# A change to a kernel

A Trainium2 kernel in raw Bass. Each change is traced through the code before it is run; then its result is given, and at the end why.

## The inputs

From the reference program:

~~~python
D_MODEL = 1024
BATCH = 1
SEQ = 512
DEPTH = 2
CHUNK = 64
N_MIXERS = 4
HEAD_DIM = 64
ROT_DIM = HEAD_DIM // 4
ROPE_THETA = 500000.0
NORM_EPS = 1e-6
QBLK = 128
NEG_INF = -1e30
A_HEADS = D_MODEL // HEAD_DIM
A_KV_HEADS = 4
WINDOW = 128
WIN_CHUNKS = WINDOW // CHUNK
B_HEADS = D_MODEL // (2 * HEAD_DIM)
C_HEADS = D_MODEL // HEAD_DIM
C_LOOKBACK = 8
MAX_REL = 256
D_HEADS = D_MODEL // HEAD_DIM
D_KV_HEADS = 4
IDX_HEADS = 8
IDX_DIM = 64
TOPK_MAX = 256
D_FF = 2816
CONV_W = 3
A_IN = (A_HEADS + 2 * A_KV_HEADS) * HEAD_DIM
B_IN = 3 * B_HEADS * 2 * HEAD_DIM
C_IN = 3 * C_HEADS * HEAD_DIM
D_IN = (D_HEADS + 2 * D_KV_HEADS) * HEAD_DIM + IDX_HEADS * IDX_DIM + IDX_DIM + IDX_HEADS
kernel_name = 'hybrid_chunk_causal_interleaved_trunk'
_drawn_inputs = setup_inputs
def setup_inputs(seed: int = 0) -> dict:
    key = jax.random.key(seed)
    ks = iter(jax.random.split(key, 32))
    f32 = jnp.float32
    def w(shape, fan_in):
        return jax.random.normal(next(ks), shape, f32) * fan_in ** -0.5
    def gain(shape):
        return 1.0 + 0.02 * jax.random.normal(next(ks), shape, f32)
    def small(shape, sc):
        return sc * jax.random.normal(next(ks), shape, f32)
    na, nb, nc, nd = (_n_layers_of(i) for i in range(N_MIXERS))
    x = jax.random.normal(next(ks), (BATCH, SEQ, D_MODEL), f32)
    offset = jax.random.randint(next(ks), (BATCH, 1), 0, 4096, dtype=jnp.int32)
    positions = (offset + jnp.arange(SEQ, dtype=jnp.int32)[None, :]).astype(jnp.int32)
    return {
        'x': x,
        'positions': positions,
        'attn_norm': gain((DEPTH, D_MODEL)),
        'ffn_norm': gain((DEPTH, D_MODEL)),
        'ffn_w_up': w((DEPTH, D_MODEL, 2 * D_FF), D_MODEL),
        'ffn_conv_w': w((DEPTH, CONV_W, D_FF), CONV_W),
        'ffn_conv_b': small((DEPTH, D_FF), 0.02),
        'ffn_w_down': w((DEPTH, D_FF, D_MODEL), D_FF),
        'a_w_in': w((na, D_MODEL, A_IN), D_MODEL),
        'a_sinks': small((na, A_HEADS), 0.5),
        'a_w_out': w((na, A_HEADS * HEAD_DIM, D_MODEL), A_HEADS * HEAD_DIM),
        'b_w_in': w((nb, D_MODEL, B_IN), D_MODEL),
        'b_lam_q1': small((nb, HEAD_DIM), 0.1),
        'b_lam_k1': small((nb, HEAD_DIM), 0.1),
        'b_lam_q2': small((nb, HEAD_DIM), 0.1),
        'b_lam_k2': small((nb, HEAD_DIM), 0.1),
        'b_subln': gain((nb, 2 * HEAD_DIM)),
        'b_w_out': w((nb, B_HEADS * 2 * HEAD_DIM, D_MODEL), B_HEADS * 2 * HEAD_DIM),
        'c_w_in': w((nc, D_MODEL, C_IN), D_MODEL),
        'c_rel_bias': small((nc, C_HEADS, 2 * MAX_REL + 1), 0.1),
        'c_w_out': w((nc, C_HEADS * HEAD_DIM, D_MODEL), C_HEADS * HEAD_DIM),
        'd_w_in': w((nd, D_MODEL, D_IN), D_MODEL),
        'd_idx_knorm': gain((nd, IDX_DIM)),
        'd_w_out': w((nd, D_HEADS * HEAD_DIM, D_MODEL), D_HEADS * HEAD_DIM),
        'final_norm': gain((D_MODEL,)),
    }
def setup_inputs(seed=0):
    import zlib
    import numpy as np
    out = dict(_drawn_inputs(seed))
    spreads = {}
    factors = {'attn_norm': 2.726,
     'ffn_conv_b': 3.625,
     'a_sinks': 64.0,
     'b_lam_q2': 190.151,
     'b_subln': 49.122,
     'final_norm': 23.215}
    for name, (base, spread) in spreads.items():
        noise = np.random.default_rng([zlib.crc32(name.encode()), seed]).standard_normal(out[name].shape)
        drawn = base * np.exp(spread * noise) if base else spread * noise
        out[name] = __import__('jax').numpy.asarray(drawn.astype(out[name].dtype))
    for name, factor in factors.items():
        out[name] = (out[name] * factor).astype(out[name].dtype)
    return out
~~~

## The kernel

This version passes the check below. Parts that the changes do not touch are left out, as marked.

~~~python
from contextlib import ExitStack
from itertools import chain
import math
import concourse.bass as bass
from concourse import mybir
P = 128
T = 512
NT = T // P
D = 1024
KC = D // P
HD = 64
UW = 384
# ... lines 13 to 16 left out
NEG = -1e30
SCALE = HD ** -0.5
THETA, ROT = 500000.0, HD // 4
HALF = ROT // 2
LAMBDA_INIT = 0.8 - 0.6 * math.exp(-0.3 * 1)
TWO_PI_PARTS = (6.28125, 0.0019350051879882812, 3.019916050561733e-07)
# ... lines 23 to 35 stand in the diff
    _landed += 16 * _dmas * (_n // 2)
    _parts += _cut * _n
ORDER = list(PHASES)
PER_UNIT_B = 3 + 4 * 4
R_CONVW, R_CONVB, R_ATTN, R_FFN, R_SUBLN, R_ALL = 0, 66, 88, 96, 104, 105
CONSTS = 1 + HALF + 4 + 10
# ... lines 42 to 49 left out
class Chain:
    def __init__(self, eng, sem):
        self.eng, self.sem, self.base, self.k = eng, sem, 0, 0
    def link(self, ins):
        ins.then_inc(self.sem, 1)
        self.k += 1
        self.eng.wait_ge(self.sem, self.base + self.k)
# ... lines 57 to 65 left out
def trunk(nc, x, positions, attn_norm, ffn_norm, ffn_w_up, ffn_conv_w, ffn_conv_b, ffn_w_down,
# ... lines 67 to 69 left out
    with ctx:
# ... lines 71 to 75 left out
        ones_d = sb("ones_d", [P, P])
# ... lines 77 to 83 left out
        w_hi = sb("w_hi", [P, 2, KC * UW], F32R)
        w_lo = sb("w_lo", [P, 2, KC * UW], F32R)
        xT = sb("xT", [P, KC, T])
        raw = sb("raw", [P, 2, KC * UW])
        htmp = sb("htmp", [P, 2, T])
        sq = sb("sq", [P, 2, T])
        rstd = sb("rstd", [P, T])
        vecs = sb("vecs", [P, 240])
        vecT = vecs[:, 0:2 * R_ALL].rearrange("p (l r) -> p l r", l=2)
        rstd_tok, lam_s = vecs[:, 2 * R_ALL:2 * R_ALL + 4], vecs[:, 2 * R_ALL + 4:2 * R_ALL + 8]
        eps, neglam, gainB = (vecs[:, 2 * R_ALL + i:2 * R_ALL + i + 1] for i in (8, 9, 10))
        nsink = sb("nsink", [P, UA * 4])
# ... lines 96 to 104 left out
        with ExitStack() as st:
            ot_hi = sb("ot_hi", [P, KC, T], F32R, st)
            ot_lo = sb("ot_lo", [P, KC, T], F32R, st)
            qk = sb("qk", [P, NT, UW], F32, st)
# ... lines 109 to 124 left out
        with ExitStack() as st:
            x_tok = sb("x_tok", [P, NT, D], F32, st)
# ... lines 127 to 133 left out
            ang = sb("ang", [P, NT, HALF], F32, st)
            turns = sb("turns", [P, NT, HALF], F32, st)
            angneg = sb("angneg", [P, NT, HALF], F32, st)
            lam = sb("lam", [P, 4, HD], F32, st)
            sink_in = sb("sink_in", [P, UA * 4], F32, st)
# ... lines 139 to 146 stand in the diff
        vec_landed = sem("vec_landed")
        sink_landed = sem("sink_landed")
        lam_landed = sem("lam_landed")
        pos_landed = sem("pos_landed")
        raw_landed = [sem("raw_landed0"), sem("raw_landed1")]
        hi_done = sem("hi_done")
        lo_done = sem("lo_done")
# ... lines 154 to 166 left out
        x_ready = sem("x_ready")
# ... lines 168 to 177 left out
        vlo_done = sem("vlo_done")
# ... lines 179 to 185 left out
        plo_done = sem("plo_done")
        s_done = sem("s_done")
        nb_done = sem("nb_done")
        exp_done = sem("exp_done")
# ... lines 190 to 195 left out
        oln_done = sem("oln_done")
        orstd_done = sem("orstd_done")
        otmp_done = sem("otmp_done")
        oproj_done = sem("oproj_done")
# ... lines 200 to 217 left out
        def qk_bank(u, c):
            return (TB, 2, 3)[c] if isinstance(u, int) and u == 0 else TB
        def pj(u, t):
            return t if isinstance(u, int) and u == 0 else PJ[t % 2]
        def values(kind, dst, s, t, bank):
            src = ps[:, bank, 2 * P:UW]
# ... lines 224 to 232 left out
        def outputs_a(dst, u, t, e):
            rows = slice(e * HD, (e + 1) * HD)
            src = ps[:, OBK, :].rearrange("p (j e c q) -> p e c j q", j=2, e=2, c=2)
# ... lines 236 to 243 left out
        def shifted(kept, tensor, u, half):
            rows = slice(half * HD, (half + 1) * HD)
# ... lines 246 to 248 left out
            return tensor[:, 0:2, :].rearrange("p c t -> p (c t)").rearrange("p (g c q) -> p g c q", g=2 * NT, c=2)
        block = ctx.enter_context(nc.Block())
        def first(ph):
            return PHASES[ph][0]
        def n_blocks(ph):
# ... lines 254 to 261 stand in the diff
            n = parts(ph)
            return i * n + (PHASES[ph][6] + (n if c is None else c + 1))
        def turn_of(ph, i, c):
            return (c + 2) % 4 if ph == "attnB" and isinstance(i, int) and i == 0 else c
        UNIT0 = {"A": 0, "B": UA}
        QFILLS = {"A": 3, "B": 2}
        FILL0 = {"A": 0, "B": UA * 3}
        NORM = {"A": 0, "F0": 1, "B": 2, "F1": 3}
        PHASE = {"A": "attnA", "B": "attnB"}
        def fill_no(kind, u, c):
            return u * QFILLS[kind] + (FILL0[kind] + c + 1)
        def tile_no(kind, u, t):
            return u * NT + (NT * UNIT0[kind] + t + 1)
        def layer(ph):
            return 0 if first(ph) < first("attnB") else 1
        def wait_used(eng, ph, i):
            l = layer(ph)
# ... lines 279 to 285 stand in the diff
                eng.wait_ge(down_done, KC * (l + 1))
            else:
                eng.wait_ge(down_used, i + ((FB - 1) * l + 1))
        @block.sync
        def _(sp):
            xv = x.rearrange("b (t p) d -> p (b t) d", p=P)
            sp.dma_start(pos_i[:, :], positions.rearrange("b (t p) -> (b t) p", p=P))\
              .then_inc(pos_landed, 16)
            sp.dma_start(grow[:, :], attn_norm[0].rearrange("(k p) -> k p", p=P))\
              .then_inc(gain_landed, 16)
            for t in range(NT):
                sp.dma_start(x_tok[:, t, :], xv[:, t, :]).then_inc(x_landed[t], 16)
            def load_attn(ph, s, i, chunks, signal):
                w, qw, kvw = (a_w_in, 256, 64) if ph == "attnA" else (b_w_in, P, P)
                wv = w[0].rearrange("(k p) n -> p k n", p=P)
                rv = raw[:, s, :].rearrange("p (k n) -> p k n", k=KC)
                sp.dma_start(rv[:, chunks, 0:qw], wv[:, chunks, bass.ds(i * qw, qw)]).then_inc(signal, 16)
                for side in range(2):
                    at = qw + side * kvw
                    sp.dma_start(rv[:, chunks, at:at + kvw],
                                 wv[:, chunks, bass.ds(i * kvw + (D if side == 0 else v_at(ph)), kvw)])\
                      .then_inc(signal, 16)
            def load(ph, s, turn, wait):
                i = 2 * turn + s
                if wait == "own":
                    sp.wait_ge(lo_done, part_done(ph, i - 2))
                elif wait == "before":
                    q = ORDER[ORDER.index(ph) - 1]
                    sp.wait_ge(lo_done, part_done(q, n_blocks(q) - 2 + s))
                if ph[:4] == "attn":
                    load_attn(ph, s, i, slice(0, KC), raw_landed[s])
# ... lines 317 to 324 stand in the diff
                    rv = raw[:, s, 0:cols(ph)].rearrange("p (k g n) -> p k g n", k=KC, g=2)
                    for g in range(2):
                        sp.dma_start(rv[:, :, g, :], wv[:, :, bass.ds(i * P + g * F, P)])\
                          .then_inc(raw_landed[s], 16)
                else:
                    wv = ffn_w_down[int(ph[4])].rearrange("(f p) n -> p f n", p=P)
                    sp.dma_start(raw[:, s, 0:D], wv[:, bass.ds(i, 1), :])\
                      .then_inc(raw_landed[s], 16)
            def v_at(ph):
                return D + 256 if ph == "attnA" else 2 * D
            def vectors(l):
                n = CONVW * FB
                sp.dma_start(vrow[R_CONVW:R_CONVW + n, l, :],
                             ffn_conv_w[l].rearrange("c (f p) -> (c f) p", p=P)).then_inc(vec_landed, 16)
                sp.dma_start(vrow[R_CONVB:R_CONVB + FB, l, :],
                             ffn_conv_b[l].rearrange("(f p) -> f p", p=P)).then_inc(vec_landed, 16)
                sp.dma_start(vrow[R_ATTN:R_ATTN + KC, l, :],
                             attn_norm[l].rearrange("(f p) -> f p", p=P)).then_inc(vec_landed, 16)
                sp.dma_start(vrow[R_FFN:R_FFN + KC, l, :],
                             ffn_norm[l].rearrange("(f p) -> f p", p=P)).then_inc(vec_landed, 16)
            load_attn("attnA", 0, 0, slice(0, KC // 2), half_landed)
            load_attn("attnA", 0, 0, slice(KC // 2, KC), raw_landed[0])
            load("attnA", 1, 0, None)
            vectors(0)
            vectors(1)
            sp.dma_start(vrow[R_SUBLN:R_SUBLN + 1, 1, :], b_subln).then_inc(vec_landed, 16)
            sp.dma_start(sink_in[:, :], a_sinks.partition_broadcast(P)).then_inc(sink_landed, 16)
            for i, v in enumerate((b_lam_q1, b_lam_k1, b_lam_q2, b_lam_k2)):
                sp.dma_start(lam[:, i, :], v.partition_broadcast(P)).then_inc(lam_landed, 16)
            for ph in ORDER:
# ... lines 355 to 357 left out
                if ph == "up1":
                    sp.wait_ge(olo_done, NT * UA + UB)
                    sp.dma_start(gain_end.rearrange("p a b -> p (a b)"), final_norm.partition_broadcast(P))\
# ... lines 361 to 364 left out
                else:
                    with sp.Fori(1, n_blocks(ph) // 2) as r:
# ... lines 367 to 369 left out
            half = D // 2
            for b in range(2 * NT):
                sp.wait_ge(y_out, b + 1)
                at = slice(b % 2 * half, (b % 2 + 1) * half)
                sp.dma_start(ov[:, b // 2, at], x_tok[:, b // 2, at]).then_inc(stored, 16)
            sp.wait_ge(stored, 16 * 2 * NT)
        @block.gpsimd
        def _(pool):
# ... lines 378 to 383 left out
            pool.memset(ones_d[:, :], 1.0 / D).then_inc(const_done, 1)
            pool.memset(eps[:, :], EPS).then_inc(const_done, 1)
# ... lines 386 to 395 left out
            def low(ph, s, i):
                n = cols(ph) // parts(ph)
                for c in range(parts(ph)):
                    at = slice(c * n, (c + 1) * n)
                    pool.wait_ge(hi_done, part_done(ph, i, c))
                    pool.tensor_tensor(w_lo[:, s, at], raw[:, s, at], w_hi[:, s, at].bitcast(F32),
                                       ALU.subtract).then_inc(lo_done, 1)
# ... lines 403 to 405 left out
        def _(pe):
            def hi_lo(out_, a_hi, a_lo, b_hi, b_lo, start, stop):
                pe.matmul(out_, a_lo, b_hi, start=start, stop=False)
                pe.matmul(out_, a_hi, b_lo, start=False, stop=False)
                return pe.matmul(out_, a_hi, b_hi, start=False, stop=stop)
# ... lines 411 to 430 left out
            def mean_square(norm):
                pe.wait_ge(ss_done, KC * norm)
                pe.matmul(ps[:, TB, :], ones_d[:, :], ssacc[:, :], start=True, stop=True)\
                  .then_inc(ms_done, 1)
            def mean_square_tok(norm):
                pe.wait_ge(ss_done, KC * norm)
# ... lines 437 to 440 left out
            def projection(kind, u, s, tiles):
                ph = PHASE[kind]
                wh = w_hi[:, s, :].rearrange("p (k n) -> p k n", k=KC)
                wl = w_lo[:, s, :].rearrange("p (k n) -> p k n", k=KC)
# ... lines 445 to 451 left out
                for t, kc in order:
                    tok = slice(t * P, (t + 1) * P)
                    if kc == 0 and not first_unit:
                        unit1 = isinstance(u, int) and u == 1 and t < 2
                        pe.wait_ge(vlo_done, tile0 + (t - NT + 1 if unit1 else t - 1))
                    if t == 0 and kc % 2 == 0:
                        pe.wait_ge(lo_done, part_done(ph, u, turn_of(ph, u, kc // 2)))
                    if first_unit and t == 0:
                        pe.wait_ge(hlo_done, KC * NORM[kind] + kc + 1)
# ... lines 461 to 475 left out
            def fill_qk(kind, u, c):
                if c == 0:
                    pe.wait_ge(rope_done, u + (UNIT0[kind] + 1))
                    if kind == "B" and not (isinstance(u, int) and u < 2):
                        pe.wait_ge(oln_done, u - 1)
# ... lines 481 to 505 left out
            def scores_a(u, t):
                if t == 0:
                    pe.wait_ge(tlo_done, fill_no("A", u, 2))
                if NT * u + t >= 2:
                    pe.wait_ge(plo_done, tile_no("A", u, t - 2))
                for j in range(2):
                    g = 2 * t + j
                    for m, (a, b) in enumerate(((qt_lo, qt_hi), (qt_hi, qt_lo), (qt_hi, qt_hi))):
                        for e in range(2):
                            rows = slice(e * HD, (e + 1) * HD)
# ... lines 516 to 518 left out
                    if t == 0 and j == 0:
                        for e in range(2):
                            rows = slice(e * HD, (e + 1) * HD)
# ... lines 522 to 524 left out
            def probs_a(u, t):
                pe.wait_ge(p_done, tile_no("A", u, t))
                transposes(s_bank(t), (0, 2, 1, 3), [prob[:, t % 2, k * P:(k + 1) * P] for k in range(4)])\
                    .then_inc(ptr_done, 1)
            def values_a(u, t):
                pe.wait_ge(plo_done, tile_no("A", u, t))
                if NT * u + t:
                    pe.wait_ge(olo_done, NT * u + t)
                if t == 0:
                    pe.wait_ge(vlo_done, NT * (u + 1))
# ... lines 535 to 537 left out
                for j in range(2):
                    q = slice(j * 2 * P, (j + 1) * 2 * P)
# ... lines 540 to 543 left out
                    ins = hi_lo(ps[:, OBK, q], vh, vl, pt_hi[:, 0, q], pt_lo[:, 0, q], start=True, stop=True)
                ins.then_inc(pv_done, 1)
            def unit_a(u):
                more = u + 1 < UA
                if u + 2 < UA:
                    ahead = projection("A", u + 2, u % 2, (0, 1))
# ... lines 550 to 560 stand in the diff
                scores_a(u, 2)
                run(slabs, n[1])
                probs_a(u, 1)
                run(slabs, n[2])
                values_a(u, 1)
                scores_a(u, 3)
# ... lines 567 to 587 left out
            def scores_b(u, t):
                if t == 0:
                    pe.wait_ge(tlo_done, fill_no("B", u, 1))
                pe.wait_ge(plo_done, tile_no("B", u, t - 2))
                q = slice(t * P, (t + 1) * P)
                n = (t + 1) * P
                for m, (a, b) in enumerate(((qt_lo, qt_hi), (qt_hi, qt_lo), (qt_hi, qt_hi))):
                    for e in range(2):
                        rows = slice(e * HD, (e + 1) * HD)
                        pe.matmul(ps[:, s_bank(t) + e, 0:n], a[rows, 0, q], b[rows, 1, 0:n], start=(m == 0),
                                  stop=False)
                for e in range(2):
                    rows = slice(e * HD, (e + 1) * HD)
# ... lines 601 to 603 left out
            def probs_b(u, t):
                pe.wait_ge(p_done, tile_no("B", u, t))
                transposes(s_bank(t), range(t + 1), [prob[:, t % 2, k * P:(k + 1) * P] for k in range(t + 1)])\
                    .then_inc(ptr_done, 1)
            def values_b(u, s, pair):
                t = 2 * pair + 1
                pe.wait_ge(plo_done, tile_no("B", u, t))
                if pair == 0:
                    pe.wait_ge(vlo_done, tile_no("B", u, NT - 1))
                    if not (isinstance(u, int) and u == 0):
                        pe.wait_ge(otmp_done, u)
                both = ps[:, OBK, (t - 1) * P:(t + 1) * P].rearrange("p (a q) -> p a q", a=2)
                passes = [(v, pt, k) for k in range(t) for v, pt in ((v_lo, pt_hi), (v_hi, pt_lo),
                                                                     (v_hi, pt_hi))]
                for i, (v, pt, k) in enumerate(passes):
                    ins = pe.matmul(both, v[:, s, k, :], pt[:, :, k * P:(k + 1) * P], start=(i == 0),
                                    stop=(i == len(passes) - 1))
                    if i == 0:
                        own = slice(t * P, (t + 1) * P)
                        for v, pt in ((v_lo, pt_hi), (v_hi, pt_lo), (v_hi, pt_hi)):
                            pe.matmul(ps[:, OBK, own], v[:, s, t, :], pt[:, 1, own], start=False, stop=False)
                ins.then_inc(pv_done, 2)
            def unit_b(u, s, more=True, more2=True):
# ... lines 627 to 639 stand in the diff
                run(slabs, n[1])
                probs_b(u, 1)
                run(slabs, n[2])
                values_b(u, s, 0)
                scores_b(u, 3)
# ... lines 645 to 652 left out
                    scores_b(u + 1, 0)
                probs_b(u, 3)
                run(slabs, n[7])
                values_b(u, s, 1)
                if more:
# ... lines 658 to 705 stand in the diff
            for u in range(UA):
                unit_a(u)
            def up_pair(l, r, is_first):
                ph, norm = f"up{l}", NORM["F0"] if l == 0 else NORM["F1"]
                for s in range(2):
                    pe.wait_ge(lo_done, part_done(ph, r * 2 + s))
                    if not is_first:
                        pe.wait_ge(u_done, r * 2 + (FB * l + s - 1))
# ... lines 714 to 720 stand in the diff
                    for g, kc in order:
                        if is_first and s == 0 and g == 0:
                            pe.wait_ge(hlo_done, KC * norm + kc + 1)
                        ins = hi_lo(ps[:, 2 * s + g, :], wh[:, kc, g, :], wl[:, kc, g, :],
                                    h_hi[:, kc, :], h_lo[:, kc, :], start=(kc == 0),
                                    stop=(kc == KC - 1))
                    ins.then_inc(up_done, 1)
                    if is_first and s == 0:
                        mean_square(norm)
            def down_pair(l, r, is_first, is_last):
# ... lines 731 to 738 left out
                for s, dc in order:
                    part = dc * parts(ph) // KC
                    if (s, part) not in begun:
                        pe.wait_ge(lo_done, part_done(ph, r * 2 + s, part))
# ... lines 743 to 747 left out
                    c = slice(dc * P, (dc + 1) * P)
                    ins = hi_lo(ps[:, dc, :], w_hi[:, s, c], w_lo[:, s, c],
# ... lines 750 to 753 left out
                    elif dc == (3 if is_first and s == 0 else KC - 1):
                        ins.then_inc(down_used, 1)
            def seed(t):
                for h in range(2):
                    for c in range(4):
                        pe.matmul(ps[:, 2 * t + h, c * P:(c + 1) * P], xT[:, 4 * h + c, t * P:(t + 1) * P],
                                  ident[:, :], is_transpose=True, start=(c == 0), stop=False)
            def down_tok_pair(r, is_first, is_last):
# ... lines 762 to 764 left out
                elif is_last:
# ... lines 766 to 772 left out
                for s, t in order:
                    if s not in begun:
                        pe.wait_ge(lo_done, part_done(ph, r * 2 + s))
# ... lines 776 to 780 left out
                    tok = slice(t * P, (t + 1) * P)
                    for h in range(2):
                        c = slice(h * T, (h + 1) * T)
                        ins = hi_lo(ps[:, 2 * t + h, :], u_hi[:, s, tok], u_lo[:, s, tok],
                                    w_hi[:, s, c], w_lo[:, s, c], start=False, stop=(is_last and s == 1))
# ... lines 786 to 808 left out
            with pe.Fori(1, UB // 2 - 1) as r:
                for s in range(2):
                    unit_b(r * 2 + s, s)
            unit_b(UB - 2, 0, more2=False)
            unit_b(UB - 1, 1, more=False, more2=False)
            out_projection(1)
            feed_forward(1)
        @block.scalar
        def _(act):
# ... lines 818 to 824 stand in the diff
                if c == 0 if wait is None else wait:
                    act.wait_ge(raw_landed[s], landed(ph, s, turn) if isinstance(turn, int)
                                else turn * (16 * PHASES[ph][3]) + landed(ph, s, 0))
                act.activation(w_hi[:, s, at], raw[:, s, at], ACT.Copy).then_inc(hi_done, 1)
            def high_after(ph, b, c=0):
                if b + 2 < n_blocks(ph):
                    high(ph, b % 2, b // 2 + 1, (ph, b), c)
                elif ph != ORDER[-1]:
                    high(ORDER[ORDER.index(ph) + 1], b % 2, 0, (ph, b), c)
            def high_whole(ph, b):
                for c in range(4):
                    high_after(ph, b, c)
            def gained(norm, dc, gain):
                act.wait_ge(x_ready, KC * norm + dc + 1)
                act.activation(h_hi[:, dc, :], xT[:, dc, :], ACT.Copy, scale=gain).then_inc(hhi_done, 1)
            def square(norm, dc):
                if KC * (norm - 1) + dc >= 2:
                    act.wait_ge(ss_done, KC * (norm - 1) + dc - 1)
                act.activation(sq[:, dc % 2, :], xT[:, dc, :], ACT.Square).then_inc(sq_done, 1)
            def rsqrt(norm, dst, src, scale=1.0):
                if norm != NORM["A"]:
                    act.wait_ge(ms_done, norm)
                act.activation(dst, src, ACT.Ln, bias=eps[:, :], scale=scale).then_inc(ln_done, 1)
                act.wait_ge(ln_done, norm + 1)
                act.activation(dst, dst, ACT.Exp, scale=-0.5).then_inc(rstd_done, 1)
            def take(kind, u, s, t):
                n = u * NT + (NT * UNIT0[kind] + t)
                if isinstance(u, int) and u == 0 and t == 0:
                    act.wait_ge(rstd_done, NORM[kind] + 1)
                act.wait_ge(proj_done, n + 1)
                b = pj(u, t)
                bank, scale = ps[:, b, :], rstd_tok[:, t:t + 1]
                if kind == "A":
                    act.activation(qk[:, t, 5 * HD:6 * HD], bank[:, 4 * HD:5 * HD], ACT.Copy, scale=scale)
                    act.activation(qk[:, t, 0:5 * HD], bank[:, 0:5 * HD], ACT.Copy, scale=scale)
                else:
                    act.activation(qk[:, t, 0:2 * P], bank[:, 0:2 * P], ACT.Copy, scale=scale)
                dst, src = values(kind, v_hi, s, t, b)
                act.activation(dst, src, ACT.Copy, scale=scale).then_inc(proj_out, 1)
            def high_qk(kind, u, c):
# ... lines 865 to 868 left out
                elif kind == "A":
# ... lines 870 to 878 left out
            def high_p(kind, u, t):
                act.wait_ge(ptr_done, tile_no(kind, u, t))
                act.activation(*probs(kind, pt_hi, t), ACT.Copy).then_inc(phi_done, 1)
            def exps_a(u, t):
                act.wait_ge(nb_done, NT * u + t + 1)
                act.activation(es[:, t, :], sd[:, t, :], ACT.Exp)
                for e in range(2):
                    for j in range(2):
                        k = 2 * e + j
                        ins = act.activation(prob[:, t % 2, k * P:(k + 1) * P],
                                             ps[:, s_bank(t) + e, j * P:(j + 1) * P], ACT.Exp,
                                             bias=nb[:, t, k:k + 1], scale=SCALE,
                                             accum_out=rowsum[:, t, k:k + 1])
                ins.then_inc(exp_done, 1)
            def exps_b(u, t):
# ... lines 894 to 899 left out
                ins.then_inc(exp_done, 1)
# ... lines 901 to 914 left out
            for kc in range(KC):
# ... lines 916 to 918 left out
                if kc < 4:
                    high("attnA", 0, 0, None, kc, wait=(kc == 2))
# ... lines 921 to 925 left out
            high("attnA", 1, 0, None, 0)
            for t in range(NT):
                take("A", 0, 0, t)
                if t < NT - 1:
                    high("attnA", 1, 0, None, t + 1)
# ... lines 931 to 944 left out
            def weights(u, c):
                if u < UA - 1:
                    high_after("attnA", u, c)
            first_scores("A", exps_a)
            for u in range(UA):
                more, more2 = u + 1 < UA, u + 2 < UA
# ... lines 951 to 975 left out
                if u == UA - 2:
                    high_whole("attnA", UA - 1)
                high_out_a(u, 2)
                high_p("A", u, 3)
                if more2:
                    take("A", u + 2, u % 2, 0)
                if more:
                    exps_a(u + 1, 0)
# ... lines 984 to 996 stand in the diff
                act.activation(u_hi[:, s, :], u_all[:, bass.ds(f, 1), :], ACT.Copy).then_inc(uhi_done, 1)
            def silu(l, s, f):
                act.wait_ge(conv_done, f + (FB * l + 1))
                act.activation(gated[:, s, :], conv[:, s, :], ACT.Silu).then_inc(silu_done, 1)
            def feed_forward(l):
# ... lines 1002 to 1007 left out
                for s in range(2):
                    high_whole(up, FB - 2 + s)
# ... lines 1010 to 1013 left out
                with act.Fori(0, FB // 2 - 1) as r:
                    for s in range(2):
                        wait_used(act, down, r * 2 + s)
                        high_u(l, s, r * 2 + (s + 2))
                        for c in range(parts(down)):
# ... lines 1019 to 1021 left out
                high("attnB", 0, 0, None, 2, wait=True)
                high("attnB", 0, 0, None, 3)
                for dc in range(KC):
                    gained(NORM["B"], dc, vecT[:, 1, R_ATTN + dc:R_ATTN + dc + 1])
                    if 3 <= dc < 5:
                        high("attnB", 0, 0, (down, FB - 2), dc - 3, wait=False)
                for dc in range(KC):
                    square(NORM["B"], dc)
                high_whole(down, FB - 1)
                act.preload_act_table_set("natural_log_exp_and_others")
                rsqrt(NORM["B"], rstd_tok[:, :], ps[:, OBK, 0:NT])
            after_out(0)
# ... lines 1034 to 1040 stand in the diff
            def high_out_b(u):
                act.wait_ge(otmp_done, u + 1)
                act.activation(ot_hi[:, bass.ds(u, 1), :], htmp[:, 0, :], ACT.Copy).then_inc(ohi_done, 1)
            def unit_b(u, s, more=True, more2=True):
                before = not (isinstance(u, int) and u == 0)
                def weights(c):
                    if isinstance(u, int) and u == UB - 1:
                        return
                    if isinstance(u, int):
                        high_after("attnB", u, c)
                    else:
                        high("attnB", s, r + 1, ("attnB", u), c)
# ... lines 1053 to 1079 left out
                if isinstance(u, int) and u == UB - 2:
                    high_whole("attnB", UB - 1)
                act.wait_ge(pv_done, tile_no("B", u, NT - 1))
                act.activation(sq[:, 0, :], ps[:, OBK, :], ACT.Square).then_inc(osq_done, 1)
                if more2:
# ... lines 1085 to 1090 left out
            with act.Fori(1, UB // 2 - 1) as r:
                for s in range(2):
                    unit_b(r * 2 + s, s)
            unit_b(UB - 2, 0, more2=False)
            unit_b(UB - 1, 1, more=False, more2=False)
            rsqrt_head(UB - 1)
            high_out_b(UB - 1)
            after_out(1)
            feed_forward(1)
            for t in range(NT):
# ... lines 1101 to 1106 left out
                act.activation(y_rstd[:, t:t + 1], y_ss[:, t, 1:2], ACT.Ln, bias=y_bias[:, t:t + 1],
                               scale=1.0 / D).then_inc(y_ln, 1)
                act.wait_ge(y_ln, t + 1)
                act.activation(y_rstd[:, t:t + 1], y_rstd[:, t:t + 1], ACT.Exp, scale=-0.5).then_inc(y_root, 1)
        @block.vector
        def _(dve):
            own = Chain(dve, dve_self)
# ... lines 1114 to 1120 stand in the diff
                                  ALU.subtract).then_inc(lo_done, 1)
            def low_after(ph, b, c=0):
                if b + 2 < n_blocks(ph):
                    low_w(ph, b % 2, b + 2, c)
                elif ph != ORDER[-1]:
                    low_w(ORDER[ORDER.index(ph) + 1], b % 2, b % 2, c)
            def low_whole(ph, b):
                for c in range(4):
                    low_after(ph, b, c)
            def add_squares(norm, dc):
                n = KC * (norm - 1) + dc
# ... lines 1132 to 1139 left out
            def low_h(norm, kc, gain):
                dve.wait_ge(hhi_done, KC * norm + kc + 1)
                dve.scalar_tensor_tensor(out=h_lo[:, kc, :], in0=xT[:, kc, :], scalar=gain,
                                         in1=h_hi[:, kc, :].bitcast(F32), op0=ALU.mult,
                                         op1=ALU.subtract).then_inc(hlo_done, 1)
            def rope(kind, u):
# ... lines 1146 to 1150 left out
                lo, hi = slice(0, HALF), slice(HALF, ROT)
# ... lines 1152 to 1158 left out
            def low_v(kind, u, s, t):
# ... lines 1160 to 1162 left out
                dve.scalar_tensor_tensor(out=dst, in0=src, scalar=rstd_tok[:, t:t + 1],
                                         in1=values(kind, v_hi, s, t, b)[0].bitcast(F32), op0=ALU.mult,
                                         op1=ALU.subtract).then_inc(vlo_done, 1)
            def low_qk(kind, u, c):
# ... lines 1167 to 1171 left out
                elif kind == "A":
# ... lines 1173 to 1175 left out
            def shift_v(u):
                dve.wait_ge(vlo_done, NT * (u + 1))
# ... lines 1178 to 1182 left out
            def low_p(kind, u, t):
                dve.wait_ge(phi_done, tile_no(kind, u, t))
                dst, src = probs(kind, pt_lo, t)
                dve.tensor_tensor(dst, src, probs(kind, pt_hi, t)[0].bitcast(F32), ALU.subtract)\
                   .then_inc(plo_done, 1)
# ... lines 1188 to 1196 left out
            def divide_a(u, t):
                dve.wait_ge(exp_done, NT * u + t + 1)
# ... lines 1199 to 1210 left out
            def combine_b(u, t):
                n = (t + 1) * P
                dve.wait_ge(exp_done, u * NT + (NT * UNIT0["B"] + t + 1))
# ... lines 1214 to 1239 left out
            dve.tensor_copy(vecT[:, 0, R_ATTN:R_ATTN + KC], ps[:, 6, 0:KC]).then_inc(posT_done, 1)
            dve.wait_ge(posT_done, 2)
            for kc in range(KC + 2):
                if kc < KC:
                    dve.wait_ge(x_tr, kc + 1)
                    dve.tensor_copy(xT[:, kc, :], ps[:, kc, :]).then_inc(x_ready, 1)
                if kc >= 2:
                    low_h(NORM["A"], kc - 2, vecT[:, 0, R_ATTN + kc - 2:R_ATTN + kc - 1])
            def little_vectors():
                dve.wait_ge(vecT_tr, 1)
                dve.tensor_copy(vecT[:, 0, 0:R_ATTN], ps[:, TB, 0:R_ATTN])
                dve.tensor_copy(vecT[:, 0, R_FFN:R_SUBLN], ps[:, TB, R_FFN:R_SUBLN]).then_inc(vecT_done, 1)
                dve.tensor_copy(vecT[:, 1, :], ps[:, TB, P:P + R_ALL]).then_inc(vecT_done, 1)
# ... lines 1253 to 1300 left out
            def weights_a(u, c):
                if u < UA - 1:
                    low_after("attnA", u, c)
            first_scores("A", maxima_a, divide_a)
            dve.wait_ge(lo_done, part_done("attnA", FIRST_LOWS - 1))
            for u in range(UA):
                more, more2 = u + 1 < UA, u + 2 < UA
# ... lines 1308 to 1335 left out
                if u == UA - 2:
                    low_whole("attnA", UA - 1)
# ... lines 1338 to 1341 left out
                if more2:
# ... lines 1343 to 1345 left out
                low_out_a(u, 3)
                if more:
                    maxima_a(u + 1, 1)
            def add_to_stream(norm, done, n, banks, gain, weights):
                late = KC + 1 if norm == NORM["B"] else 2 if gain else 1
# ... lines 1351 to 1357 stand in the diff
                    weights(dc)
                    if dc >= late:
# ... lines 1360 to 1368 stand in the diff
                dve.wait_ge(uhi_done, f + (FB * l + 1))
                dve.tensor_tensor(u_lo[:, s, :], u_all[:, bass.ds(f, 1), :].rearrange("p a b -> p (a b)"),
                                  u_hi[:, s, :].bitcast(F32), ALU.subtract).then_inc(ulo_done, 1)
            def gate(l, s, f):
                def w(row):
                    return vecT[:, l, bass.ds(f + row, 1)]
                a, c = normed[:, s, :], conv[:, s, :]
                dve.wait_ge(up_done, f + (FB * l + 1))
                own.link(dve.tensor_tensor(a, ps[:, 2 * s, :], rstd[:, :], ALU.mult))
# ... lines 1378 to 1383 left out
                own.link(dve.tensor_tensor(a, ps[:, 2 * s + 1, :], rstd[:, :], ALU.mult))
                dve.wait_ge(silu_done, f + (FB * l + 1))
                dve.tensor_tensor(u_all[:, bass.ds(f, 1), :].rearrange("p a b -> p (a b)"), gated[:, s, :],
                                  a, ALU.mult).then_inc(u_done, 1)
            def feed_forward(l):
                up, down = f"up{l}", f"down{l}"
                dve.wait_ge(rstd_done, (NORM["F0"] if l == 0 else NORM["F1"]) + 1)
# ... lines 1391 to 1396 left out
                for s in range(2):
                    gate(l, s, FB - 2 + s)
                    low_whole(up, FB - 2 + s)
                    low_u(l, s, s)
                with dve.Fori(0, FB // 2 - 1) as r:
                    for s in range(2):
                        low_u(l, s, r * 2 + (s + 2))
                        for c in range(parts(down)):
                            low_w(down, s, r * 2 + (s + 2), c)
                def weights(dc):
                    if 5 <= dc < 7:
                        low_w("attnB", 0, 0, dc - 5)
                if l == 0:
                    low_w("attnB", 0, 0, 2)
                    low_w("attnB", 0, 0, 3)
                    add_to_stream(NORM["B"], down_done, 0, range(KC), (1, R_ATTN), weights)
                    low_whole(down, FB - 1)
            after_out(0)
            feed_forward(0)
            def norm_head(u):
                dve.wait_ge(orstd_done, u + 1)
                dve.scalar_tensor_tensor(out=htmp[:, 0, :], in0=ps[:, OBK, :], scalar=gainB[:, :],
                                         in1=rstd[:, :], op0=ALU.mult, op1=ALU.mult).then_inc(otmp_done, 1)
            def low_out_b(u):
                dve.wait_ge(ohi_done, u + (NT * UA + 1))
                dve.tensor_tensor(ot_lo[:, bass.ds(u, 1), :].rearrange("p a b -> p (a b)"), htmp[:, 0, :],
                                  ot_hi[:, bass.ds(u, 1), :].rearrange("p a b -> p (a b)").bitcast(F32),
                                  ALU.subtract).then_inc(olo_done, 1)
            def unit_b(u, s, more=True, more2=True):
                before = not (isinstance(u, int) and u == 0)
# ... lines 1427 to 1520 left out
~~~

## The check

Each version is built for the chip and then run in the instruction-level simulator with its race detector on. The run must end, and the outputs must be finite and agree with the reference within bounds. A version can fail by a data race, a semaphore race, a deadlock, NaN or inf, wrong values, a read of memory that it has not written, or a refusal by the build. The simulator fills memory that was never written with NaN and refuses most reads of bytes that still belong to an earlier tile. The race detector takes semaphore waits and drains, with what follows from them, as order. Queue order serves between TensorE's matmuls and transposes, except in the row-tile case below; on another engine it does not order a compute instruction's write after an earlier compute instruction's read, whatever the distance. It also counts as data races, when nothing orders them, two engines on one PSUM bank and 32-partition quadrant, reads included; two matmuls from different row tiles of one tiling mode into one bank and quadrant; and two Pool instructions in which different Q7 cores both read or both write the same 16 partitions, the cores being counted from each operand's start partition. A wait on an engine's compute instruction covers its earlier compute instructions. Most reads of SBUF or PSUM bytes last written under another tensor's name are refused, padding included.

## Change 1, to the kernel above

~~~diff
--- before.py
+++ after.py
@@ -23,13 +23,14 @@
 ROUND = 12582912.0
 PI_BELOW = 3.1415925
 UA, UB = 4, 8
-OB, ODC = 4, 2
+OUT_BLOCKS = ((0, 3), (3, 3), (6, 1), (7, 1))
+OB = len(OUT_BLOCKS)
 PHASES = {}
 _first = _landed = _parts = 0
 for _name, _n, _cols, _dmas, _cut in (
-        ("attnA", UA, KC * UW, 3, 4), ("outA", OB, KC * ODC * P, 1, 4),
+        ("attnA", UA, KC * UW, 3, 4), ("outA", OB, None, 1, 4),
         ("up0", FB, KC * 2 * P, 2, 1), ("down0", FB, D, 1, 2),
-        ("attnB", UB, KC * UW, 3, 4), ("outB", OB, KC * ODC * P, 1, 4),
+        ("attnB", UB, KC * UW, 3, 4), ("outB", OB, None, 1, 4),
         ("up1", FB, KC * 2 * P, 2, 1), ("down1", FB, D, 1, 2)):
     PHASES[_name] = (_first, _n, _cols, _dmas, _landed, _cut, _parts)
     _first += _n
@@ -139,8 +140,9 @@
             angcos = sb("angcos", [P, NT, HALF], F32, st)
         ps = ctx.enter_context(nc.psum_tensor("ps", [P, 8, T], F32))
         PJ, TB, OBK = (0, 1), 6, 7
-        OUT_BANKS = ((0, 1, TB, 3), (0, 1, 2, 3))
+        OUT_BANKS = ((0, 1, TB, 3, 2, 5, 4, OBK), (0, 1, TB, 3, 2, 4, 5, OBK))
         OUT_AHEAD = (6, 7)
+        LAST_MS = 5
         def s_bank(t):
             return 2 + 2 * (t % 2)
         x_landed = [sem(f"x_landed{t}") for t in range(NT)]
@@ -254,8 +256,12 @@
             return PHASES[ph][1]
         def landed(ph, s, turn):
             return PHASES[ph][4] + 16 * PHASES[ph][3] * (turn + 1)
-        def cols(ph):
-            return PHASES[ph][2]
+        def cols(ph, i=0):
+            return KC * P * OUT_BLOCKS[i][1] if ph[:3] == "out" else PHASES[ph][2]
+        def out_block(dc):
+            for b, (dc0, n) in enumerate(OUT_BLOCKS):
+                if dc0 <= dc < dc0 + n:
+                    return b, dc - dc0
         def parts(ph):
             return PHASES[ph][5]
         def part_done(ph, i, c=None):
@@ -279,7 +285,7 @@
             if ph[:4] == "attn":
                 eng.wait_ge(proj_done, i * NT + (NT * (UNIT0[ph[4]] + 1)))
             elif ph[:3] == "out":
-                eng.wait_ge(oproj_done, i * ODC + (KC * l + ODC))
+                eng.wait_ge(oproj_done, KC * l + sum(OUT_BLOCKS[i]))
             elif ph[:2] == "up":
                 eng.wait_ge(up_done, i + (FB * l + 1))
             elif isinstance(i, int) and i == FB - 1:
@@ -317,8 +323,9 @@
                 elif ph[:3] == "out":
                     w = a_w_out if ph == "outA" else b_w_out
                     wv = w[0].rearrange("(k p) n -> p k n", p=P)
-                    rv = raw[:, s, 0:cols(ph)].rearrange("p (k n) -> p k n", k=KC)
-                    sp.dma_start(rv, wv[:, :, bass.ds(i * ODC * P, ODC * P)])\
+                    dc0, n = OUT_BLOCKS[i]
+                    rv = raw[:, s, 0:cols(ph, i)].rearrange("p (k n) -> p k n", k=KC)
+                    sp.dma_start(rv, wv[:, :, bass.ds(dc0 * P, n * P)])\
                       .then_inc(raw_landed[s], 16)
                 elif ph[:2] == "up":
                     wv = ffn_w_up[int(ph[2])].rearrange("(k p) n -> p k n", p=P)
@@ -550,11 +557,11 @@
                 elif more:
                     ahead = out_ahead(0, (0, 1), range(4))
                 else:
-                    ahead = chain(out_ahead(0, (2,), range(6)), out_ahead(0, (0, 1), range(4, 6)),
-                                  out_ahead(0, (3,), range(6)))
+                    ahead = chain(out_ahead(0, (2,), range(4)), out_ahead(0, (0, 1, 2), range(4, 6)),
+                                  *(out_ahead(0, (dc,), range(6)) for dc in (3, 4, 5)))
                 slabs = chain(projection("A", u + 1, (u + 1) % 2, (2, 3)) if more else (), ahead)
                 n = (4, 3, 5, 2, 2, 2, 1, 1, 4) if u + 2 < UA else (4, 3, 5, 1, 1, 1, 1, 1, 3) if more \
-                    else (3, 0, 3, 0, 3, 0, 1, 0, 4)
+                    else (4, 1, 4, 1, 4, 0, 2, 0, 4)
                 probs_a(u, 0)
                 run(slabs, n[0])
                 values_a(u, 0)
@@ -627,13 +634,14 @@
                 if more2:
                     ahead = projection("B", u + 2, s, (0, 1))
                 elif more:
-                    ahead = out_ahead(1, (0, 1), range(3))
+                    ahead = out_ahead(1, (0, 1), range(4))
                 else:
-                    ahead = chain(out_ahead(1, (0, 1), range(3, 7)), out_ahead(1, (3,), range(7)),
-                                  out_ahead(1, (2,), range(7)))
+                    ahead = chain(out_ahead(1, (0, 1), range(4, 6)), out_ahead(1, (2,), range(6)),
+                                  out_ahead(1, (0, 1, 2), range(6, 7)),
+                                  *(out_ahead(1, (dc,), range(7)) for dc in (3, 4, 5)))
                 slabs = chain(projection("B", u + 1, 1 - s, (2, 3)) if more else (), ahead)
-                n = (4, 4, 4, 2, 2, 1, 3, 3, 1) if more2 else (4, 4, 4, 1, 1, 1, 2, 1, 0) if more else \
-                    (4, 2, 2, 0, 4, 0, 0, 4, 1)
+                n = (4, 4, 4, 2, 2, 1, 3, 3, 1) if more2 else (4, 4, 4, 1, 2, 2, 2, 1, 0) if more else \
+                    (4, 2, 4, 0, 6, 0, 0, 5, 2)
                 probs_b(u, 0)
                 run(slabs, n[0])
                 scores_b(u, 2)
@@ -658,48 +666,59 @@
                     scores_b(u + 1, 1)
                 run(slabs, n[8])
                 pe.wait_ge(osq_done, u + 1)
-                pe.matmul(ps[:, TB, :], ones_d[:, :], osq[:, :], start=True, stop=True)\
+                pe.matmul(ps[:, TB if more else LAST_MS, :], ones_d[:, :], osq[:, :], start=True, stop=True)\
                   .then_inc(oms_done, 1)
                 run(slabs, 24)
             def out_products(l, dc, chunks):
-                ph, s = ("outA", "outB")[l], dc // ODC % 2
-                wh = w_hi[:, s, 0:cols(ph)].rearrange("p (k n) -> p k n", k=KC)
-                wl = w_lo[:, s, 0:cols(ph)].rearrange("p (k n) -> p k n", k=KC)
-                c = slice(dc % ODC * P, (dc % ODC + 1) * P)
+                ph, (b, e) = ("outA", "outB")[l], out_block(dc)
+                wh = w_hi[:, b % 2, 0:cols(ph, b)].rearrange("p (k n) -> p k n", k=KC)
+                wl = w_lo[:, b % 2, 0:cols(ph, b)].rearrange("p (k n) -> p k n", k=KC)
+                c = slice(e * P, (e + 1) * P)
                 for kc in chunks:
-                    ins = hi_lo(ps[:, OUT_BANKS[l][dc % 4], :], wh[:, kc, c], wl[:, kc, c],
+                    ins = hi_lo(ps[:, OUT_BANKS[l][dc], :], wh[:, kc, c], wl[:, kc, c],
                                 ot_hi[:, kc, :], ot_lo[:, kc, :], start=(kc == 0), stop=(kc == KC - 1))
                 if kc == KC - 1:
                     ins.then_inc(oproj_done, 1)
+            def bank_free(l, dc):
+                last = ("AB"[l], (UA, UB)[l] - 1)
+                if dc < 2:
+                    pe.wait_ge(vlo_done, tile_no(*last, NT - 1))
+                elif dc == 2 and l == 1:
+                    pe.wait_ge(oln_done, UB - 1)
+                elif dc == 3:
+                    pe.wait_ge(exp_done, tile_no(*last, 2))
+                elif dc == 4:
+                    pe.wait_ge(plo_done, tile_no(*last, 2))
+                elif dc == 5 and l == 0:
+                    pe.wait_ge(exp_done, tile_no(*last, 3))
+                elif dc == (6 if l == 0 else 5):
+                    pe.wait_ge(plo_done, tile_no(*last, 3))
+                elif dc == 6:
+                    pe.wait_ge(oln_done, UB)
+                elif dc == 7 and l == 1:
+                    pe.wait_ge(otmp_done, UB)
             def out_ahead(l, dcs, chunks):
                 ph = ("outA", "outB")[l]
                 for kc in chunks:
                     for dc in dcs:
-                        pe.wait_ge(lo_done, part_done(ph, dc // ODC, kc * parts(ph) // KC))
+                        pe.wait_ge(lo_done, part_done(ph, out_block(dc)[0], kc * parts(ph) // KC))
                         if kc == 0:
-                            last = ("AB"[l], (UA, UB)[l] - 1)
-                            if dc < 2:
-                                pe.wait_ge(vlo_done, tile_no(*last, NT - 1))
-                            elif dc == 2 and l == 1 or dc == 3 and l == 0:
-                                pe.wait_ge(plo_done, tile_no(*last, 2))
-                            elif dc == 3:
-                                pe.wait_ge(exp_done, tile_no(*last, 2))
+                            bank_free(l, dc)
                         pe.wait_ge(olo_done, NT * (kc // 2 + 1) if l == 0 else NT * UA + kc + 1)
                         out_products(l, dc, (kc,))
                         yield
             def out_projection(l):
                 pe.wait_ge(olo_done, NT * UA + UB * l)
-                norm = NORM["F0"] if l == 0 else NORM["F1"]
                 for dc in range(KC):
-                    if dc >= 4:
-                        pe.wait_ge(x_ready, KC * norm + dc - 3)
-                    ahead = OUT_AHEAD[l] if dc < 4 else 0
+                    ahead = OUT_AHEAD[l] if dc < 6 else 0
+                    if not ahead:
+                        bank_free(l, dc)
                     ph = ("outA", "outB")[l]
                     for c in range(parts(ph)):
                         n = KC // parts(ph)
                         rows = range(max(ahead, c * n), (c + 1) * n)
                         if rows:
-                            pe.wait_ge(lo_done, part_done(ph, dc // ODC, c))
+                            pe.wait_ge(lo_done, part_done(ph, out_block(dc)[0], c))
                             out_products(l, dc, rows)
             osq = sq[:, 0, :]
             start_unit0("A")
@@ -714,7 +733,7 @@
                     wh = w_hi[:, s, 0:cols(ph)].rearrange("p (k g n) -> p k g n", k=KC, g=2)
                     wl = w_lo[:, s, 0:cols(ph)].rearrange("p (k g n) -> p k g n", k=KC, g=2)
                     if is_first:
-                        pe.wait_ge(x_ready, KC * norm + (6 if s == 0 else KC))
+                        pe.wait_ge(x_ready, KC * norm + (2 if s == 0 else 5))
                     order = [(g, kc) for g in range(2) for kc in range(KC)]
                     if is_first and s == 0:
                         order.sort(key=lambda x: x[1])
@@ -818,7 +837,7 @@
             def high(ph, s, turn, used=None, c=0, wait=None):
                 if c >= parts(ph):
                     return
-                n = cols(ph) // parts(ph)
+                n = (cols(ph, 2 * turn + s) if ph[:3] == "out" else cols(ph)) // parts(ph)
                 at = slice(c * n, (c + 1) * n)
                 if used is not None and c == 0:
                     wait_used(act, *used)
@@ -984,13 +1003,12 @@
                 high_out_a(u, 3)
             def after_out(l):
                 ph, norm = ("outA", "outB")[l], NORM["F0"] if l == 0 else NORM["F1"]
-                for b in range(OB):
-                    for e in range(ODC):
-                        dc = ODC * b + e
-                        gained(norm, dc, vecT[:, l, R_FFN + dc:R_FFN + dc + 1])
-                        square(norm, dc)
-                        for c in range(2):
-                            high_after(ph, b, 2 * e + c)
+                for dc in range(KC):
+                    gained(norm, dc, vecT[:, l, R_FFN + dc:R_FFN + dc + 1])
+                    for b in {0: (0,), 3: (1,), 6: (2,)}.get(dc, ()):
+                        high_whole(ph, b)
+                    square(norm, dc)
+                high_whole(ph, 3)
                 rsqrt(norm, rstd[:, :], ps[:, TB, :])
             def high_u(l, s, f):
                 act.wait_ge(u_done, f + (FB * l + 1))
@@ -1034,7 +1052,8 @@
             feed_forward(0)
             def rsqrt_head(u):
                 act.wait_ge(oms_done, u + 1)
-                act.activation(rstd[:, :], ps[:, TB, :], ACT.Ln, bias=eps[:, :], scale=float(D // P))\
+                bank = LAST_MS if isinstance(u, int) and u == UB - 1 else TB
+                act.activation(rstd[:, :], ps[:, bank, :], ACT.Ln, bias=eps[:, :], scale=float(D // P))\
                    .then_inc(oln_done, 1)
                 act.wait_ge(oln_done, u + 1)
                 act.activation(rstd[:, :], rstd[:, :], ACT.Exp, scale=-0.5).then_inc(orstd_done, 1)
@@ -1114,7 +1133,7 @@
             def low_w(ph, s, i, c=0):
                 if c >= parts(ph):
                     return
-                n = cols(ph) // parts(ph)
+                n = (cols(ph, i) if ph[:3] == "out" else cols(ph)) // parts(ph)
                 at = slice(c * n, (c + 1) * n)
                 dve.wait_ge(hi_done, part_done(ph, i, turn_of(ph, i, c)))
                 dve.tensor_tensor(w_lo[:, s, at], raw[:, s, at], w_hi[:, s, at].bitcast(F32),
@@ -1351,7 +1370,7 @@
                 for dc in range(KC + late):
                     if dc < KC:
                         dve.wait_ge(done, n + dc + 1)
-                        dve.tensor_tensor(xT[:, dc, :], xT[:, dc, :], ps[:, banks[dc % len(banks)], :],
+                        dve.tensor_tensor(xT[:, dc, :], xT[:, dc, :], ps[:, banks[dc], :],
                                           ALU.add).then_inc(x_ready, 1)
                     if gain and 1 <= dc <= KC:
                         low_h(norm, dc - 1, vecT[:, gain[0], gain[1] + dc - 1:gain[1] + dc])
@@ -1360,9 +1379,8 @@
                         add_squares(norm, dc - late)
             def after_out(l):
                 def weights(dc):
-                    if 1 <= dc <= KC:
-                        for c in range(2):
-                            low_after(("outA", "outB")[l], (dc - 1) // ODC, 2 * ((dc - 1) % ODC) + c)
+                    for b in {2: (0,), 5: (1,), 6: (2,), KC + 1: (3,)}.get(dc, ()):
+                        low_whole(("outA", "outB")[l], b)
                 add_to_stream(NORM["F0"] if l == 0 else NORM["F1"], oproj_done, KC * l, OUT_BANKS[l],
                               (l, R_FFN), weights)
             def low_u(l, s, f):
~~~

### Trace

1. The diff, hunk by hunk.
- Constants: `OUT_BLOCKS` of 3, 3, 1, 1 column chunks; `OB` stays 4.
- Banks: eight-entry `OUT_BANKS`; `LAST_MS = 5`.
- `cols(ph, i)`, `out_block(dc)`; `wait_used` on `oproj_done`.
- SP load of output weights into `raw`.
- Slab lists and counts of the last unit in `unit_a` and of the last two units in `unit_b`.
- The last head's mean square moves from TB (6) to bank 5.
- `out_products`, `bank_free`, `out_ahead`, `out_projection` rewritten.
- `up_pair`: `x_ready` thresholds 2 and 5 instead of 6 and 8.
- ACT `high`, `after_out`, `rsqrt_head`; DVE `low_w`, `add_to_stream`, `after_out`.

2. Sizes. Block 0 has `KC*P*3 = 3072` columns, exactly one slot of `raw`, `w_hi`, `w_lo` (`KC*UW = 3072`). Blocks 2 and 3 have 1024. With four parts these are 768 = 2×384 and 256 = 2×128, two kc rows per part in both shapes, so `kc * parts // KC` names the right part. `out_block` gives slots 0, 1, 0, 1 for blocks 0..3, and `e*P` stays inside the row. One DMA per block and four parts per block leave `landed` and `part_done` unchanged.

3. Does a register reach `OUT_BLOCKS[i]`? `high_after` passes Python b on ACT and `low_after` on DVE, and `cols(ph, i)` is computed only for "out". On SP the visible `Fori` branch would give a register for i, but the condition of its `else:` (lines 361 to 364) is left out. Three of those lines fit a static branch for four-block phases, as `Fori(1, 2)` would be one trip. Undetermined, not a shown fault. Pool's `low` uses `cols(ph)` without i; its calls are omitted, but DVE's `lo_done` wait up to `FIRST_LOWS - 1` of attnA points to attnA only.

4. Slot reuse. Block 2 overwrites slot 0 after `wait_used`: `sum((0,3)) = 3`, hence products 0..2 done. Block 3 waits 6, up block 0 waits 7, up block 1 waits 8. Raw slot 0 is reloaded after `lo_done` of block 0, whose low follows its high. DVE's `w_lo` write follows `hi_done`, which follows the same wait. Closed.

5. Does the new ACT/DVE interleaving cycle? ACT: gained 0, high block 2 (oproj 3), square 0, gained 1, square 1, gained 2, square 2, gained 3, high block 3 (oproj 6), square 3, and so on. DVE trip 2: add 2, `low_h(1)` (gained 1), low block 2, squares 0. PE needs none of these for dc 0..5.
- Trip 5: add 5 (oproj 6), `low_h(4)`; ACT is past high block 3 and square 3, whose `ss_done` +2 came in trip 3. Then low block 3.
- Trip 6: oproj 7 needs block 2's lows, from trip 2. `low_h(5)` follows square 4 (`ss_done` +3, trip 4). The low of up 0 follows gained 6 and its high (oproj 7).
- Trip 7: oproj 8 uses block 3's lows from trip 5.
- Trip 9: the low of up 1 follows square 7, which needs `ss_done` +6 from trip 7.
Highs and lows both go block 2, 3, up 0, up 1, so the counts agree. No cycle.

6. Layer 0 banks (0,1,6,3,2,5,4,7).
- dc 3, bank 3: scores of t = 2 occupy banks 2 and 3, transposes return only to `s_bank(t)` = 2. `exp_done` of tile 2 covers the exponentials, which follow the maxima through `nb_done`.
- dc 4, bank 2: `plo_done` tile 2, the reader of the transposes.
- dc 5, bank 5: `exp_done` tile 3. dc 6, bank 4: `plo_done` tile 3.
- dc 7, OBK: no `bank_free` branch, but `out_projection` opens with `olo_done >= NT * UA`, behind all output reads.
- dc 2, TB: no wait in either layer 0 case; scores of the last unit wait `tlo_done` of its last fill, so TB's transposes have been read before.

7. Layer 1 banks (0,1,6,3,2,4,5,7).
- dc 2 waits `oln_done >= 7`: head 6's mean square, the last one in TB, has been read.
- Bank 5 takes the last mean square: its t = 3 scores were consumed before `p_done` in `probs_b(u, 3)`. `rsqrt_head` selects bank 5 for u = 7.
- dc 6, bank 5, waits `oln_done >= 8`, after that read. dc 5, bank 4, waits `plo_done` tile 3. dc 7 waits `otmp_done` 8, and ACT's Square of OBK precedes it through `osq_done`.
All are ordered by bank, as the Trainium skill's PSUM page asks of two engines. Each bank holds one accumulation group, so no `first_mm` clears another's bits.

8. Slab counts. Unit B6: out_ahead gives 8 steps; the B7 list is 4 + 6 + 3 + 7×3 = 34. `n` sums to 23, then `run(slabs, 24)` takes the last 11. kc coverage: dc 0 and 1 get 0..3 in unit 6, then 4, 5, 6; dc 2..5 get 0..6. `OUT_AHEAD[1] = 7` matches. Unit A last: 4 + 6 + 18 = 28 against 20 in `n`. The old list was 6 + 4 + 6 = 16 against 14, so a final drain must exist; its size stands in omitted lines. It needs at least 9, since the 1 of `n[3]` is run only with `more`; B's is 24.

9. Can an early wait block PE? In B7, `n[0]` takes dc 0 and 1, kc 4 and 5 (`olo_done` up to 22, head 5). `n[1] = 2` starts dc 2 before `probs_b(u, 1)` and waits `oln_done >= 7`, i.e. ACT's `rsqrt_head(6)`. If ACT placed that after `high_p` of tile 1, PE would stop. `values_b(u, s, 0)` already needs `otmp_done >= 7`, so the head precedes that point, but its place relative to `high_p` 1 is in lines 1053 to 1079, omitted. Its own input, `oms_done` 7, is issued at the end of unit 6, so an early place is feasible. Not settled by printed lines. The kc 6 steps now come later (`n[4]`) than formerly (`n[2]`), and dc 3 starts in `n[4]`, dc 4 at step 20 in `n[7]`. dc 3's wait concerns tile 2's exponentials, which PE has by then needed itself; dc 4 waits `plo_done` tile 2, whose transposes PE has by then issued.

10. `up_pair`. s = 0 writes banks 0 and 1, read by adds 0 and 1: `x_ready` +2. s = 1 writes banks 2 and 3, held by dc 4 and 3 in both layers: +5. `mean_square` writes TB after `ss_done`, beyond all adds. The s = 1 products use all of h after s = 0 waited each `hlo_done`. Later bank use, in down, lies behind `rstd_done`. Closed. DVE's `banks[dc]` has eight entries in every call, `range(KC)` included.

11. Weighing. Every printed ordering closes. The riskiest new access is the last mean square in bank 5 with dc 6 following it, closed by `pe.wait_ge(oln_done, UB)`. What remains open is the omitted place of `rsqrt_head`, A's final drain and SP's static branch, each with a natural benign reading. The forecast is a pass, with a deadlock at the `oln_done` wait as the main alternative.

Verdict before the run: it passes the check (chance of passing: 77 in 100).

### Result

The version passed the check. It also gave the right result on a Trainium2 chip.

## Why change 1 passed

A near version deadlocked:

~~~text
DeadlockException: Deadlock detected!
simulate(): machine quiescent with 23 timeline(s) still parked — deadlock:
  Core 0: DVE waits for ACT, ACT waits for DVE.
  The program has branches, so an instruction said to be still to come may never run.
  Core 0: DVE is stuck at I-5730 (TensorTensor, kernel.py:1139): hi_done (Sem110) is 33 and must be >= 34. ACT I-4468 (Activation, kernel.py:8
~~~

From that version to this one:

~~~diff
--- before.py
+++ after.py
@@ -1380,5 +1380,5 @@
             def after_out(l):
                 def weights(dc):
-                    for b in {2: (0,), 5: (1,), 6: (2,), 7: (3,)}.get(dc, ()):
+                    for b in {2: (0,), 5: (1,), 6: (2,), KC + 1: (3,)}.get(dc, ()):
                         low_whole(("outA", "outB")[l], b)
                 add_to_stream(NORM["F0"] if l == 0 else NORM["F1"], oproj_done, KC * l, OUT_BANKS[l],
~~~

The place most open to failure is the reordered split of output and first feed-forward weights, where ACT and DVE wait on each other inside `after_out`. ACT runs `square(norm, 7)` and only then `high_whole(ph, 3)`. That square waits for `ss_done` +6, the increment of `add_squares` for chunk 5. With `late` = 2, DVE issues it in trip 7, after `weights(7)`.

In the near version `7: (3,)` made trip 7 call `low_whole` on block 3, which is the low split of up block 1. It waits for that block's `hi_done`, due only after square 7, while the square's count stands behind this wait in DVE's stream.

The message fits: attnA gives 16 parts, outA 16, up block 0 one, so 33; `part_done` of up block 1 is 34. DVE is "stuck" at a `TensorTensor` needing 34. The ACT end of the message is cut off, so its wait in square 7 is likely, by the code.

`KC + 1: (3,)` moves the low to trip 9. The squares of chunks 5 and 6 have then been issued in trips 7 and 8, square 7 runs, and the high follows. The rule comes from the code: a wait must not stand ahead, on its own engine, of an increment its producer needs.

The trace in hindsight. Step 5 decided it: its trip 9 line, "follows square 7, which needs `ss_done` +6 from trip 7", is the dependency that the near version breaks.

Step 9 is false in "dc 4 at step 20 in `n[7]`": 4 + 6 + 3 + 7 = 20 steps precede it, so it is the 21st, still in `n[7]`.

Steps 3 (SP's branch, Pool's `low` calls), 8 (A's final drain) and 9 (the place of `rsqrt_head` before PE's early `oln_done` wait) rested on left-out lines. The passing check settles that none of these blocks the run or spoils its result; the chip run also gave the right result.

To carry over. When weight splits are moved within a loop shared by two engines, check for each trip that no wait stands ahead of an increment on the same engine that the awaited producer itself needs.
